# PSUM accumulation of the split float32 product in the FFN up-projection

A Trainium2 kernel in Tile, reviewed for correctness before it was run.

## The reference

~~~python
import jax, jax.numpy as jnp
from jax import lax
import numpy as np
D_MODEL = 2048
BATCH = 1
SEQ = 256
DEPTH = 1
D_CONV = D_MODEL // 2
CONV_GROUPS = 8
CONV_K = 31
D_SGU = D_MODEL // 2
SGU_GROUPS = 8
SGU_HEAD = D_SGU // SGU_GROUPS
CHUNK = 128
D_FF = 5632
FFN_K = 3
N_MOD = 6
D_IN = 2 * D_CONV + 2 * D_SGU + 2 * D_MODEL
EPS = 1e-6
kernel_name = "hybrid_conformer_gmlp_convffn_adaln"
def rms_norm(x, g):
    xf = x.astype(jnp.float32)
    y = xf * lax.rsqrt(jnp.mean(xf * xf, axis=-1, keepdims=True) + EPS)
    return (y * g.astype(jnp.float32)).astype(x.dtype)
def layer_norm(x, g, b):
    xf = x.astype(jnp.float32)
    mu = jnp.mean(xf, axis=-1, keepdims=True)
    var = jnp.mean(jnp.square(xf - mu), axis=-1, keepdims=True)
    y = (xf - mu) * lax.rsqrt(var + EPS)
    return (y * g.astype(jnp.float32) + b.astype(jnp.float32)).astype(x.dtype)
def causal_dwconv(x, w, b):
    k, ch = w.shape
    y = lax.conv_general_dilated(
        x, w.astype(x.dtype)[:, None, :], window_strides=(1,), padding=[(k - 1, 0)],
        dimension_numbers=("NWC", "WIO", "NWC"), feature_group_count=ch)
    return y + b.astype(x.dtype)
def setup_inputs(seed: int = 0) -> dict:
    key = jax.random.key(seed)
    ks = jax.random.split(key, 24)
    L, D = DEPTH, D_MODEL
    n = lambda k, shape, s: jax.random.normal(k, shape, jnp.float32) * s
    return {
        "x": n(ks[0], (BATCH, SEQ, D), 1.0),
        "c": n(ks[1], (BATCH, D), 1.0),
        "w_ada": n(ks[2], (L, D, N_MOD * D), 0.5 * D ** -0.5),
        "b_ada": n(ks[3], (L, N_MOD * D), 0.01),
        "norm1_g": 1.0 + n(ks[4], (L, D), 0.02),
        "w_in": n(ks[5], (L, D, D_IN), D ** -0.5),
        "b_in": n(ks[6], (L, D_IN), 0.01),
        "conv_dw_w": n(ks[7], (L, CONV_K, D_CONV), CONV_K ** -0.5),
        "conv_dw_b": n(ks[8], (L, D_CONV), 0.01),
        "conv_ln_g": 1.0 + n(ks[9], (L, D_CONV), 0.02),
        "conv_ln_b": n(ks[10], (L, D_CONV), 0.01),
        "w_conv_out": n(ks[11], (L, D_CONV, D), D_CONV ** -0.5),
        "sgu_ln_g": 1.0 + n(ks[12], (L, D_SGU), 0.02),
        "sgu_ln_b": n(ks[13], (L, D_SGU), 0.01),
        "w_spatial": n(ks[14], (L, SGU_GROUPS, CHUNK, CHUNK), CHUNK ** -0.5),
        "b_spatial": 1.0 + n(ks[15], (L, SGU_GROUPS, CHUNK), 0.01),
        "w_sgu_out": n(ks[16], (L, D_SGU, D), D_SGU ** -0.5),
        "w_out": n(ks[17], (L, D, D), D ** -0.5),
        "norm2_g": 1.0 + n(ks[18], (L, D), 0.02),
        "w_up": n(ks[19], (L, D, 2 * D_FF), D ** -0.5),
        "ffn_dw_w": n(ks[20], (L, FFN_K, 2 * D_FF), FFN_K ** -0.5),
        "ffn_dw_b": n(ks[21], (L, 2 * D_FF), 0.01),
        "w_down": n(ks[22], (L, D_FF, D), D_FF ** -0.5),
        "final_g": 1.0 + n(ks[23], (D,), 0.02),
    }
def reference(x, c, w_ada, b_ada, norm1_g, w_in, b_in, conv_dw_w, conv_dw_b, conv_ln_g,
              conv_ln_b, w_conv_out, sgu_ln_g, sgu_ln_b, w_spatial, b_spatial, w_sgu_out,
              w_out, norm2_g, w_up, ffn_dw_w, ffn_dw_b, w_down, final_g):
    B, S, D = x.shape
    n_chunks = S // CHUNK
    causal_mask = jnp.tril(jnp.ones((CHUNK, CHUNK), dtype=x.dtype))
    c_act = jax.nn.silu(c)
    for l in range(DEPTH):
        mod = (c_act @ w_ada[l] + b_ada[l])[:, None, :]
        shift1, scale1, gate1, shift2, scale2, gate2 = jnp.split(mod, N_MOD, axis=-1)
        h = rms_norm(x, norm1_g[l]) * (1.0 + scale1) + shift1
        proj = h @ w_in[l] + b_in[l]
        a_in, s_in, gates = jnp.split(proj, [2 * D_CONV, 2 * D_CONV + 2 * D_SGU], axis=-1)
        a_val, a_gate = jnp.split(a_in, 2, axis=-1)
        a = a_val * jax.nn.sigmoid(a_gate)
        a = causal_dwconv(a, conv_dw_w[l], conv_dw_b[l])
        a = jax.nn.silu(layer_norm(a, conv_ln_g[l], conv_ln_b[l]))
        y_a = a @ w_conv_out[l]
        z = jax.nn.gelu(s_in, approximate=False)
        u, v = jnp.split(z, 2, axis=-1)
        v = layer_norm(v, sgu_ln_g[l], sgu_ln_b[l])
        v = v.reshape(B, n_chunks, CHUNK, SGU_GROUPS, SGU_HEAD)
        ws = w_spatial[l] * causal_mask
        v = jnp.einsum("gts,bnsgc->bntgc", ws, v) + b_spatial[l].T[:, :, None]
        y_b = (u * v.reshape(B, S, D_SGU)) @ w_sgu_out[l]
        g_a, g_b = jnp.split(gates, 2, axis=-1)
        merged = jax.nn.sigmoid(g_a) * y_a + jax.nn.sigmoid(g_b) * y_b
        x = x + gate1 * (merged @ w_out[l])
        h = rms_norm(x, norm2_g[l]) * (1.0 + scale2) + shift2
        up = causal_dwconv(h @ w_up[l], ffn_dw_w[l], ffn_dw_b[l])
        val, gt = jnp.split(up, 2, axis=-1)
        x = x + gate2 * ((jax.nn.silu(gt) * val) @ w_down[l])
    return rms_norm(x, final_g)
_first_inputs = setup_inputs
def setup_inputs(seed=0):
    import zlib
    import numpy as np
    out = dict(_first_inputs(seed))
    spreads = {}
    factors = {'b_ada': 5.306,
     'norm1_g': 8.0,
     'b_in': 22.381,
     'conv_dw_b': 188.77,
     'conv_ln_g': 200.0,
     'conv_ln_b': 200.0,
     'sgu_ln_g': 200.0,
     'sgu_ln_b': 200.0,
     'b_spatial': 200.0,
     'norm2_g': 64.0,
     'ffn_dw_b': 139.823,
     'final_g': 23.204}
    for name, (base, spread) in spreads.items():
        noise = np.random.default_rng([zlib.crc32(name.encode()), seed]).standard_normal(out[name].shape)
        drawn = base * np.exp(spread * noise) if base else spread * noise
        out[name] = __import__('jax').numpy.asarray(drawn.astype(out[name].dtype))
    for name, factor in factors.items():
        out[name] = (out[name] * factor).astype(out[name].dtype)
    return out
_narrow_inputs = setup_inputs
def setup_inputs(seed=0):
    out = dict(_narrow_inputs(seed))
    wider = {'conv_ln_g': 12.0,
     'conv_ln_b': 12.0,
     'sgu_ln_g': 4.35,
     'sgu_ln_b': 8.15,
     'b_spatial': 5.86,
     'final_g': 3.19}
    for name, times in wider.items():
        mean = out[name].mean()
        out[name] = (mean + times * (out[name] - mean)).astype(out[name].dtype)
    return out
_drawn_inputs = setup_inputs
def setup_inputs(seed=0):
    import zlib
    import numpy as np
    out = dict(_drawn_inputs(seed))
    spreads = {}
    factors = {'conv_ln_b': 3.615}
    for name, (base, spread) in spreads.items():
        noise = np.random.default_rng([zlib.crc32(name.encode()), seed]).standard_normal(out[name].shape)
        drawn = base * np.exp(spread * noise) if base else spread * noise
        out[name] = __import__('jax').numpy.asarray(drawn.astype(out[name].dtype))
    for name, factor in factors.items():
        out[name] = (out[name] * factor).astype(out[name].dtype)
    return out
~~~

## The kernel before

This version passed the check below.

~~~python
from contextlib import ExitStack
import numpy as np
import concourse.bass as bass
import concourse.tile as tile
from concourse import mybir
from concourse.masks import make_identity
from concourse._compat import with_exitstack
F32 = mybir.dt.float32
F32R = mybir.dt.float32r
AF = mybir.ActivationFunctionType
ALU = mybir.AluOpType
AX = mybir.AxisListType
PSUM = bass.MemoryType.PSUM
P = 128
D = 2048
S = 256
NT = S // P
KT = D // P
DC = 1024
DS = 1024
G = 8
CK = 31
DFF = 5632
NF = DFF // P
EPS = 1e-6
SEG = 24
SHARES = dict(v=(1.19, 0.72), a=(1.12, 0.62), u=(1.08, 0.63), g=(1.06, 0.51), so=(1.11, 0.55), co=(1.06, 0.0), wo=(0.88, 0.0), up=(0.96, 0.0))
ACT_TAPS = range(6, CK, 6)
LOOK = 2
CP_BUFS = 2
NV = 2
AFTER_K = 1
HURRY = 200
RAW_BUFS = 4
HI_BUFS = 3
PADS = dict(T0=384)
C_C = 0
C_G1 = C_C + KT
C_BADA = C_G1 + KT
C_BIN = C_BADA + 6 * KT
C_CW = C_BIN + 64
C_CB = C_CW + 8 * CK
C_LG = C_CB + 8
C_LB = C_LG + 8
C_SG = C_LB + 8
C_SB = C_SG + 8
C_G2 = C_SB + 8
C_FW = C_G2 + KT
C_FB = C_FW + 3 * 2 * NF
NCOL = C_FB + 2 * NF
J_AV, J_AG, J_U, J_V, J_GA, J_GB = 0, 8, 16, 24, 32, 48
@with_exitstack
def trunk(ctx, tc, xin, cvec, rows, wada, wa0, wa1, wv, wu, wg, wso, wco, wsT, wout, wup0, wup, wdn, out):
    nc = tc.nc
    ctx.enter_context(nc.allow_low_precision(reason="exact two-part split of float32 operands"))
    big = ctx.enter_context(tc.tile_pool(name="big", bufs=1))
    wp = ctx.enter_context(tc.tile_pool(name="wp", bufs=1))
    keep = ctx.enter_context(tc.tile_pool(name="keep", bufs=1))
    tp = ctx.enter_context(tc.tile_pool(name="tp", bufs=2))
    pp = ctx.enter_context(tc.tile_pool(name="pp", bufs=8, space=PSUM))
    def psum(name="ps"):
        return pp.tile([P, 512], F32, tag="ps", name=name)
    pads = dict(PADS)
    def place(shape, dt, tag, name):
        if pads.get(tag):
            pad = big.tile([P, pads.pop(tag) // 4], F32, tag=f"pad{tag}", name=f"pad{tag}")
            nc.gpsimd.memset(pad, 0.0)
        return big.tile(shape, dt, tag=tag, name=name)
    def slot(i, shape, name, dt=F32):
        return place(shape, dt, f"T{i}", name)
    def t1(name, n=S):
        return tp.tile([P, n], F32, tag="t1", name=name, bufs=7)
    def t2(name):
        return tp.tile([P, 512], F32, tag="t2", name=name, bufs=4)
    def small(n, name):
        return tp.tile([P, n], F32, tag=f"sm{n}", name=name, bufs=4)
    cv = keep.tile([P, NCOL], F32, tag="cv", name="cv")
    nc.sync.dma_start(out=cv, in_=cvec)
    xs = [slot(t, [P, D], f"xs{t}") for t in range(NT)]
    for t in range(NT):
        nc.sync.dma_start(out=xs[t], in_=xin[:, t, :])
    ident = keep.tile([P, P], F32, tag="ident", name="ident")
    make_identity(nc, ident)
    ones = keep.tile([P, P], F32, tag="ones", name="ones")
    nc.gpsimd.memset(ones, 1.0)
    lnones = keep.tile([P, P], F32, tag="lnones", name="lnones")
    nc.gpsimd.memset(lnones, 1.0 / DC)
    mhalf = keep.tile([P, NT], F32, tag="mhalf", name="mhalf")
    nc.gpsimd.memset(mhalf, -0.5)
    def bcast_cols(dst, cols, n, name):
        ps = psum(f"bc{name}")
        for i in range(n):
            nc.tensor.transpose(ps[:, i * P:(i + 1) * P], cols[:, i:i + 1].broadcast_to([P, P]), ident)
        nc.scalar.copy(dst, ps[:, :n * P])
    def rsqrt(dst, v, name):
        n = v.shape[1]
        r0 = small(n, f"r0{name}")
        nc.gpsimd.tensor_tensor(r0, v, mhalf[:, :n], op=ALU.pow)
        t = small(n, f"rt{name}")
        nc.vector.tensor_tensor(t, r0, r0, op=ALU.mult)
        nc.vector.scalar_tensor_tensor(t, t, -0.5, v, op0=ALU.mult, op1=ALU.mult)
        nc.vector.scalar_tensor_tensor(dst, t, 1.5, r0, op0=ALU.add, op1=ALU.mult)
    def rms_rstd(ss, name):
        n = ss.shape[1]
        v = small(n, f"v{name}")
        nc.vector.tensor_reduce(v, ss, axis=AX.X, op=ALU.add)
        nc.vector.tensor_scalar(v, v, 1.0 / D, EPS, op0=ALU.mult, op1=ALU.add)
        r = small(n, f"r{name}")
        rsqrt(r, v, name)
        return r
    last = {}
    def split(hi, lo, src):
        nc.scalar.activation(hi, src, AF.Copy)
        return nc.vector.tensor_tensor(lo, src, hi.bitcast(F32), op=ALU.subtract)
    def load_raw(src, name):
        n = src.shape[-1]
        raw = wp.tile([P, 2048], F32, tag="raw", name=f"raw_{name}", bufs=RAW_BUFS)[:, :n]
        nc.sync.dma_start(out=raw, in_=src)
        return raw
    def load_split(src, name, places=None):
        raw = load_raw(src, name)
        if places is None:
            hi = wp.tile([P, 2048], F32R, tag="hi", name=f"hi_{name}", bufs=HI_BUFS)
            lo = wp.tile([P, 2048], F32R, tag="lo", name=f"lo_{name}", bufs=HI_BUFS)
        else:
            hi, lo = places[:, 0, :], places[:, 1, :]
        last["split"] = split(hi, lo, raw)
        return [(hi[:, h * 1024:(h + 1) * 1024], lo[:, h * 1024:(h + 1) * 1024]) for h in range(2)]
    def mm3(ps, wH, wL, aH, aL, start, stop, **kw):
        nc.tensor.matmul(ps, wH, aH, start=start, stop=False, **kw)
        nc.tensor.matmul(ps, wH, aL, start=False, stop=False, **kw)
        nc.tensor.matmul(ps, wL, aH, start=False, stop=stop, **kw)
    def mm3a(ps, aH, aL, wH, wL, start, stop, **kw):
        nc.tensor.matmul(ps, aH, wH, start=start, stop=False, **kw)
        nc.tensor.matmul(ps, aH, wL, start=False, stop=False, **kw)
        nc.tensor.matmul(ps, aL, wH, start=False, stop=stop, **kw)
    cact = keep.tile([P, KT], F32, tag="cact", name="cact")
    nc.scalar.activation(cact, cv[:, C_C:C_C + KT], AF.Sigmoid)
    nc.vector.tensor_tensor(cact, cact, cv[:, C_C:C_C + KT], op=ALU.mult)
    cbc = place([P, D], F32, "cbc", "cbc")
    for q in range(4):
        bcast_cols(cbc[:, q * 512:(q + 1) * 512], cact[:, 4 * q:4 * q + 4], 4, f"c{q}")
    def ada_block(which, j, dst):
        w = wp.tile([P, 2048], F32, tag="raw", name=f"ada{which}_{j}", bufs=RAW_BUFS)
        nc.sync.dma_start(out=w, in_=wada[which, j])
        nc.vector.scalar_tensor_tensor(w, w, 1.0, cbc, op0=ALU.mult, op1=ALU.mult, accum_out=dst)
    def ada_cols(which):
        return keep.tile([P, KT], F32, tag=f"mod{which}", name=f"mod{which}")
    def bada(which, a=0, b=KT):
        return cv[:, C_BADA + which * KT + a:C_BADA + which * KT + b]
    def sumsq(src, acc, name):
        jk = t2(f"jk{name}")
        return nc.scalar.activation(jk, src, AF.Square, accum_out=acc)
    def transposes(x, xT, q, name):
        for k2 in range(2 * q, 2 * q + 2):
            ps = psum(f"tr{name}{k2}")
            for kk in range(2):
                for t in range(NT):
                    k = 2 * k2 + kk
                    nc.tensor.transpose(ps[:, (kk * NT + t) * P:(kk * NT + t + 1) * P], x[t][:, k * P:(k + 1) * P], ident)
            nc.scalar.copy(xT[k2 // 4][:, 2 * (k2 % 4):2 * (k2 % 4) + 2, :], ps)
    xT = [slot(2 + i, [P, 8, S], f"xT{i}") for i in range(2)]
    ss1 = tp.tile([P, NT, 4], F32, tag="ss", name="ss1")
    for t in range(NT):
        for q in range(4):
            sumsq(xs[t][:, q * 512:(q + 1) * 512], ss1[:, t, q:q + 1], f"1{t}{q}")
    for q in range(4):
        transposes(xs, xT, q, "x")
    rrow = keep.tile([P, S], F32, tag="rrow", name="rrow1", bufs=1)
    bcast_cols(rrow, rms_rstd(ss1, "1"), NT, "r1")
    def make_h(hH, hL, src, gs, sh, rrow, name):
        h = t1(f"h{name}")
        nc.vector.scalar_tensor_tensor(h, src, gs, rrow, op0=ALU.mult, op1=ALU.mult)
        nc.scalar.activation(hH, h, AF.Identity, bias=sh)
        return nc.vector.scalar_tensor_tensor(hL, h, sh, hH.bitcast(F32), op0=ALU.add, op1=ALU.subtract)
    hH = place([P, KT, S], F32R, "hH", "hH")
    hL = place([P, KT, S], F32R, "hL", "hL")
    pa = [psum(f"pa{j}") for j in range(4)] + [psum(f"pv0{j}") for j in range(NV // 2)]
    sc1, sh1 = ada_cols(1), ada_cols(0)
    bsc1 = keep.tile([P, KT], F32, tag="bsc1", name="bsc1")
    nc.vector.tensor_scalar_add(bsc1, bada(1), 1.0)
    gab4 = [slot(i, [P, 4, 2 * S], f"gab{i}") for i in (0, 1, 2, 4)]
    gab = [gab4[j // 4][:, j % 4, :] for j in range(KT)]
    def gate_half(j, kh):
        ps = psum(f"pg{kh}{j}")
        parts = load_split(wg[kh, j], f"g{kh}{j}")
        for half in range(2):
            hi, lo = parts[half]
            for kk in range(8):
                k = 8 * kh + kk
                cs = slice(kk * P, (kk + 1) * P)
                mm3(ps[:, half * S:(half + 1) * S], hi[:, cs], lo[:, cs], hH[:, k, :], hL[:, k, :], kk == 0, kk == 7)
        return ps
    for k in range(KT):
        c = slice(k, k + 1)
        ada_block(1, k, sc1[:, c])
        ada_block(0, k, sh1[:, c])
        gs, sh = small(1, f"gs{k}"), small(1, f"sh{k}")
        nc.vector.scalar_tensor_tensor(gs, sc1[:, c], bsc1[:, c], cv[:, C_G1 + k:C_G1 + k + 1], op0=ALU.add, op1=ALU.mult)
        nc.vector.tensor_tensor(sh, sh1[:, c], bada(0, k, k + 1), op=ALU.add)
        make_h(hH[:, k, :], hL[:, k, :], xT[k // 8][:, k % 8, :], gs, sh, rrow, k)
        n0 = wa0.shape[-1]
        raw = load_raw(wa0[k], f"a{k}")
        hi = wp.tile([P, 2048], F32R, tag="hi", name=f"hi_a{k}", bufs=HI_BUFS)[:, :n0]
        lo = wp.tile([P, 2048], F32R, tag="lo", name=f"lo_a{k}", bufs=HI_BUFS)[:, :n0]
        split(hi, lo, raw)
        for j in range(4 + NV // 2):
            for half in range(2):
                cs = slice((2 * j + half) * P, (2 * j + half + 1) * P)
                mm3(pa[j][:, half * S:(half + 1) * S], hi[:, cs], lo[:, cs], hH[:, k, :], hL[:, k, :],
                    k == 0 and half == 0, k == KT - 1, skip_group_check=True)
        if k >= 8:
            for j in (2 * (k - 8), 2 * (k - 8) + 1):
                ps = gate_half(j, 0)
                nc.scalar.copy(gab[j], ps)
    bg = {"conv": [], "ada": []}
    credit = {"conv": 0.0, "ada": 0.0}
    def pump(phase, pe, dve):
        fill, share = SHARES[phase]
        us = fill * pe - dve
        if not (bg["conv"] and bg["ada"]):
            share = 1.0 if bg["conv"] else 0.0
        for key, part in (("conv", us * share), ("ada", us * (1 - share))):
            credit[key] += part
            while bg[key] and credit[key] >= bg[key][0][0]:
                cost, f = bg[key].pop(0)
                credit[key] -= cost
                f()
            if not bg[key]:
                credit[key] = 0.0
    def drain(key):
        while bg[key]:
            bg[key].pop(0)[1]()
    apad = place([P, 9216 // 4], F32, "apad", "apad")[:, :8 * (S + CK - 1)].rearrange("p (j s) -> p j s", j=8)
    nc.gpsimd.memset(apad[:, :, 0:CK - 1], 0.0)
    ycf = slot(3, [P, 8, S], "yc")
    def glu(j, ps):
        sg = t1(f"sg{j}")
        nc.scalar.activation(sg, ps[:, S:2 * S], AF.Sigmoid, bias=cv[:, C_BIN + J_AG + j:C_BIN + J_AG + j + 1])
        nc.vector.scalar_tensor_tensor(apad[:, j, CK - 1:], ps[:, 0:S], cv[:, C_BIN + J_AV + j:C_BIN + J_AV + j + 1], sg,
                                       op0=ALU.add, op1=ALU.mult)
    def conv_tap(j, k):
        w0 = C_CW + j * CK
        src = apad[:, j, k:k + S]
        if k == 0:
            nc.scalar.activation(ycf[:, j, :], src, AF.Identity, scale=cv[:, w0:w0 + 1], bias=cv[:, C_CB + j:C_CB + j + 1])
        else:
            nc.vector.scalar_tensor_tensor(ycf[:, j, :], src, cv[:, w0 + k:w0 + k + 1], ycf[:, j, :], op0=ALU.mult, op1=ALU.add)
    def queue_conv(j2):
        ready = {}
        def products(k):
            if k in ACT_TAPS:
                ready[k] = t = tp.tile([P, 2, S], F32, tag="cp", name=f"cp{j2}_{k}", bufs=CP_BUFS)
                for i in range(2):
                    w = C_CW + (2 * j2 + i) * CK + k
                    nc.scalar.activation(t[:, i, :], apad[:, 2 * j2 + i, k:k + S], AF.Copy, scale=cv[:, w:w + 1])
        for k in range(CK):
            def f(k=k):
                products(k + LOOK)
                if k in ready:
                    y = ycf[:, 2 * j2:2 * j2 + 2, :]
                    nc.vector.tensor_tensor(y, y, ready.pop(k), op=ALU.add)
                else:
                    conv_tap(2 * j2, k)
                    conv_tap(2 * j2 + 1, k)
            bg["conv"].append((0.0 if k == 0 else 0.6 if k in ACT_TAPS else 0.68, f))
    def ln_steps():
        def s1():
            pm = psum("lnm")
            for j in range(8):
                nc.tensor.matmul(pm[:, :S], lnones, ycf[:, j, :], start=(j == 0), stop=(j == 7))
            nc.scalar.copy(mrow, pm[:, :S])
        def s2(h):
            nc.vector.tensor_tensor(ycf[:, 4 * h:4 * h + 4, :], ycf[:, 4 * h:4 * h + 4, :], mrow.unsqueeze(1).broadcast_to([P, 4, S]), op=ALU.subtract)
        def s3():
            pq = st["pq"] = psum("lnv")
            for j in range(8):
                sq = t1(f"sq{j}")
                nc.scalar.activation(sq, ycf[:, j, :], AF.Square)
                nc.tensor.matmul(pq[:, :S], lnones, sq, start=(j == 0), stop=(j == 7))
        def s5():
            pq, vv = st["pq"], st["vv"]
            for t in range(NT):
                jk = tp.tile([P, P], F32, tag="jkd", name=f"jkd{t}")
                nc.vector.scalar_tensor_tensor(jk, pq[:, t * P:(t + 1) * P], 1.0, ident, op0=ALU.mult, op1=ALU.mult, accum_out=vv[:, t:t + 1])
            nc.vector.tensor_scalar_add(vv, vv, EPS)
            rsqrt(st["rr"], vv, "c")
        def s6():
            bcast_cols(crow, st["rr"], NT, "cr")
        def s4(h):
            nc.vector.tensor_tensor(ycf[:, 4 * h:4 * h + 4, :], ycf[:, 4 * h:4 * h + 4, :], crow.unsqueeze(1).broadcast_to([P, 4, S]), op=ALU.mult)
        mrow = tp.tile([P, S], F32, tag="mrow", name="mrow", bufs=1)
        crow = tp.tile([P, S], F32, tag="crow", name="crow", bufs=1)
        st = {"vv": tp.tile([P, NT], F32, tag="lnvv", name="lnvv", bufs=1), "rr": tp.tile([P, NT], F32, tag="lnrr", name="lnrr", bufs=1)}
        return [(0.0, s1), (1.1, lambda: s2(0)), (1.1, lambda: s2(1)), (0.0, s3), (3.0, s5), (3.0, s6), (1.1, lambda: s4(0)), (1.1, lambda: s4(1))]
    g1c, sh2, sc2, g2c = ada_cols(2), ada_cols(3), ada_cols(4), ada_cols(5)
    def ada_bias(which, dst):
        nc.vector.tensor_tensor(dst, dst, bada(which), op=ALU.add)
    def gate_rows(which, cols, name, tag):
        g = place([P, D], F32, tag, name)
        ada_bias(which, cols)
        for q in range(4):
            bcast_cols(g[:, q * 512:(q + 1) * 512], cols[:, 4 * q:4 * q + 4], 4, f"{name}{q}")
        return g
    for which, dst in ((2, g1c), (4, sc2), (3, sh2)):
        for j in range(KT):
            bg["ada"].append((2.25, lambda which=which, dst=dst, j=j: ada_block(which, j, dst[:, j:j + 1])))
    def mm_tile(ps, parts, aH, aL, kts=KT):
        for k in range(kts):
            hi, lo = parts[k // 8]
            cs = slice((k % 8) * P, (k % 8 + 1) * P)
            mm3(ps, hi[:, cs], lo[:, cs], aH[:, k, :], aL[:, k, :], k == 0, k == kts - 1)
    for j in range(4):
        glu(j, pa[j])
    queue_conv(0)
    queue_conv(1)
    sp = slot(6, [P, 2, 1024], "sp")
    nc.sync.dma_start(out=sp[:, 0, :], in_=wsT)
    nc.sync.dma_start(out=sp[:, 1, :], in_=rows[0:1, :].broadcast_to([P, 1024]))
    nc.gpsimd.affine_select(out=sp[:, 0, :].rearrange("s (g t) -> s g t", g=G), in_=sp[:, 0, :].rearrange("s (g t) -> s g t", g=G),
                            compare_op=ALU.is_ge, fill=0.0, base=0, pattern=[[0, G], [1, P]], channel_multiplier=-1)
    pv = [[psum(f"pv{t}{c}") for c in range(2)] for t in range(NT)]
    v = slot(7, [P, NT, DS], "v")
    st6 = tp.tile([P, NT, 2, 6], F32, tag="st6", name="st6", bufs=1)
    def v_turn(j, vt):
        for t in range(NT):
            nc.tensor.transpose(pv[t][j // 4][:, (j % 4) * P:(j % 4 + 1) * P], vt[:, t * P:(t + 1) * P], ident)
        if j % 4 == 3:
            for t in range(NT):
                nc.vector.bn_stats(st6[:, t, j // 4, :], pv[t][j // 4])
    turns = []
    for j in range(8):
        if j < NV:
            ps = pa[4 + j // 2][:, (j % 2) * S:(j % 2 + 1) * S]
        else:
            ps = psum(f"pvc{j}")[:, :S]
            mm_tile(ps, load_split(wv[j - NV], f"v{j}"), hH, hL)
        vt = t1(f"vt{j}")
        nc.scalar.activation(vt, ps, AF.Gelu, bias=cv[:, C_BIN + J_V + j:C_BIN + J_V + j + 1])
        while turns:
            turns.pop(0)()
        turns.append(lambda j=j, vt=vt: v_turn(j, vt))
        if j >= NV:
            pump("v", 5.15, 2.9)
    vmf = []
    def v_steps():
        mv = tp.tile([P, NT, 2], F32, tag="mv", name="mv")
        vr, rv, nm = small(NT, "vr"), small(NT, "rv"), small(NT, "nm")
        def stats():
            for t in range(NT):
                nc.vector.bn_aggr(mv[:, t, :], st6[:, t, :, :])
                nc.vector.tensor_scalar_add(vr[:, t:t + 1], mv[:, t, 1:2], EPS)
            rsqrt(rv, vr, "v")
            for t in range(NT):
                nc.vector.scalar_tensor_tensor(nm[:, t:t + 1], mv[:, t, 0:1], -1.0, rv[:, t:t + 1], op0=ALU.mult, op1=ALU.mult)
        def norm():
            for t in range(NT):
                for c in range(2):
                    nc.scalar.activation(v[:, t, c * 512:(c + 1) * 512], pv[t][c], AF.Identity, scale=rv[:, t:t + 1], bias=nm[:, t:t + 1])
        def bias(g4):
            rs = psum(f"rs{g4}")
            nc.tensor.matmul(rs, ones, sp[:, 0, g4 * 512:(g4 + 1) * 512], start=True, stop=True)
            for g in range(4 * g4, 4 * g4 + 4):
                gs = slice(g * P, (g + 1) * P)
                nc.vector.scalar_tensor_tensor(sp[:, 1, gs], rs[:, (g % 4) * P:(g % 4 + 1) * P], cv[:, C_SB + g:C_SB + g + 1], sp[:, 1, gs],
                                               op0=ALU.mult, op1=ALU.add)
        def mix(t, g4):
            if not vmf:
                vmf.append(slot(5, [P, G, S], "vm"))
            pm = psum(f"pm{t}{g4}")
            for g in range(4 * g4, 4 * g4 + 4):
                gs, ps = slice(g * P, (g + 1) * P), slice((g % 4) * P, (g % 4 + 1) * P)
                nc.tensor.matmul(pm[:, ps], v[:, t, gs], sp[:, 0, gs], start=True, stop=True)
            for g in range(4 * g4, 4 * g4 + 4):
                gs, ps = slice(g * P, (g + 1) * P), slice((g % 4) * P, (g % 4 + 1) * P)
                nc.vector.scalar_tensor_tensor(vmf[0][:, g, t * P:(t + 1) * P], pm[:, ps], cv[:, C_SG + g:C_SG + g + 1], sp[:, 1, gs],
                                               op0=ALU.mult, op1=ALU.add)
        return [turns.pop(0), lambda: (bias(0), bias(1)), stats, norm] + [lambda t=t, g4=g4: mix(t, g4) for g4 in range(2) for t in range(NT)]
    vsteps = v_steps()
    for j in range(4, 8):
        ps = psum(f"pa{j}")
        for half in range(2):
            mm_tile(ps[:, half * S:(half + 1) * S], load_split(wa1[2 * (j - 4) + half], f"a1{j}{half}"), hH, hL)
            if vsteps:
                vsteps.pop(0)()
            pump("a", 5.15, 3.1)
        glu(j, ps)
        if j % 2:
            queue_conv(j // 2)
    def hurried(f):
        def g():
            with tc.high_priority(offset=HURRY):
                f()
        return g
    bg["conv"] += [(c, hurried(f)) for c, f in ln_steps()]
    uv = vmf[0]
    for j in range(8):
        ps = psum(f"pu{j}")
        mm_tile(ps[:, :S], load_split(wu[j], f"u{j}"), hH, hL)
        u = t1(f"u{j}")
        nc.scalar.activation(u, ps[:, :S], AF.Gelu, bias=cv[:, C_BIN + J_U + j:C_BIN + J_U + j + 1])
        nc.vector.tensor_tensor(uv[:, j, :], u, uv[:, j, :], op=ALU.mult)
        pump("u", 5.15, 2.65)
    for j in range(KT):
        ps = gate_half(j, 1)
        nc.vector.tensor_tensor(gab[j], gab[j], ps, op=ALU.add)
        pump("g", 5.15, 2.9)
        for half, jj in ((0, J_GA + j), (1, J_GB + j)):
            nc.scalar.activation(gab[j][:, half * S:(half + 1) * S], gab[j][:, half * S:(half + 1) * S], AF.Sigmoid,
                                 bias=cv[:, C_BIN + jj:C_BIN + jj + 1])
    for j2 in range(8):
        raw = load_raw(wso[j2], f"so{j2}")
        ps = psum(f"pso{j2}")
        for half in range(2):
            for k in range(8):
                c0 = half * 1024 + k * P
                nc.tensor.matmul(ps[:, half * S:(half + 1) * S], raw[:, c0:c0 + P], uv[:, k, :], start=(k == 0), stop=(k == 7))
        for half in range(2):
            j = 2 * j2 + half
            nc.vector.tensor_tensor(gab[j][:, S:2 * S], gab[j][:, S:2 * S], ps[:, half * S:(half + 1) * S], op=ALU.mult)
        pump("so", 6.9, 0.7)
    drain("conv")
    aH = place([P, 8, S], F32R, "apad", "aH")
    aL = slot(6, [P, 8, S], "aL", F32R)
    for j in range(8):
        nc.scalar.activation(ycf[:, j, :], ycf[:, j, :], AF.Silu, scale=cv[:, C_LG + j:C_LG + j + 1], bias=cv[:, C_LB + j:C_LB + j + 1])
        if j % 4 == 3:
            hs = slice(j - 3, j + 1)
            split(aH[:, hs, :], aL[:, hs, :], ycf[:, hs, :])
    mH = place([P, KT, S], F32R, "hH", "mH")
    mL = place([P, KT, S], F32R, "hL", "mL")
    for j2 in range(8):
        parts = load_split(wco[j2], f"co{j2}")
        ps = psum(f"pco{j2}")
        for half in range(2):
            mm_tile(ps[:, half * S:(half + 1) * S], parts[half:half + 1], aH, aL, 8)
        for half in range(2):
            j = 2 * j2 + half
            m = t1(f"m{j}")
            nc.vector.tensor_tensor(m, gab[j][:, 0:S], ps[:, half * S:(half + 1) * S], op=ALU.mult)
            nc.vector.tensor_tensor(m, m, gab[j][:, S:2 * S], op=ALU.add)
            split(mH[:, j, :], mL[:, j, :], m)
        pump("co", 5.15, 4.3)
    x2 = [slot(7, [P, D], "x20"), slot(3, [P, D], "x21")]
    for t in range(NT):
        nc.sync.dma_start(out=x2[t], in_=xin[:, t, :])
    later = []
    def proj_T(blk, groups, aHf, aLf, gate, after, rate, pref, apart=False):
        groups = list(groups)
        def block(ps, g, parts, ts, first, last):
            for kk in range(4):
                k = 4 * g + kk
                hi, lo = parts[kk // 2]
                cs = slice((kk % 2) * 512, (kk % 2 + 1) * 512)
                for t in ts:
                    tk = slice(t * P, (t + 1) * P)
                    mm3a(ps[t], aHf(k)[:, tk], aLf(k)[:, tk], hi[:, cs], lo[:, cs], first and kk == 0, last and kk == 3)
        def residual(ps, c, t):
            cs = slice(c * 512, (c + 1) * 512)
            tm = t2(f"res{pref}{c}{t}")
            with tc.high_priority(offset=HURRY):
                nc.vector.tensor_tensor(tm, ps[t], gate()[:, cs], op=ALU.mult)
                nc.vector.tensor_tensor(x2[t][:, cs], x2[t][:, cs], tm, op=ALU.add)
                after(c, t, cs)
        for c in range(4):
            ps = [psum(f"po{pref}{c}{t}") for t in range(NT)]
            if apart and c == 3:
                kept = {}
                for gi, g in enumerate(groups):
                    places = place([P, 2, 2048], F32R, ("hH", "hL")[gi], f"kept{gi}") if gi < 2 else None
                    kept[g] = load_split(blk(c, g), f"{pref}{c}_{g}", places)
                    block(ps, g, kept[g], [0], gi == 0, gi == len(groups) - 1)
                residual(ps, c, 0)
                order = groups[:-3:-1] + groups[:2] + groups[2:-2]
                for gi, g in enumerate(order):
                    parts = kept[g] if gi < 4 else load_split(blk(c, g), f"{pref}{c}_{g}again")
                    block(ps, g, parts, [1], gi == 0, gi == len(order) - 1)
                residual(ps, c, 1)
                break
            for gi, g in enumerate(groups):
                parts = load_split(blk(c, g), f"{pref}{c}_{g}")
                at_end = gi == len(groups) - 1
                for ts in ([0], [1]) if at_end else ([0, 1],):
                    block(ps, g, parts, ts, gi == 0, at_end)
                if rate:
                    pump("wo", 5.15, rate)
                if gi == 0:
                    while later:
                        later.pop(0)()
            with ExitStack() as behind:
                if c == 3 and pref == "wo":
                    up0.append(load_split(wup0[0], "up00"))
                    behind.enter_context(tc.issue_after(last["split"].ins))
                for t in range(NT):
                    residual(ps, c, t)
    up0 = []
    ss2 = tp.tile([P, NT, 4], F32, tag="ss", name="ss2")
    x2T = [slot(i, [P, 8, S], f"x2T{i}") for i in range(2)]
    gate1 = {}
    def get_gate1():
        if not gate1:
            gate1["g"] = gate_rows(2, g1c, "gate1", "T2")
        return gate1["g"]
    def after_out(c, t, cs):
        last["act"] = sumsq(x2[t][:, cs], ss2[:, t, c:c + 1], f"2{c}{t}")
        if t == NT - 1:
            later.append(lambda: transposes(x2, x2T, c, "y"))
    while len(bg["ada"]) > 2 * KT:
        bg["ada"].pop(0)[1]()
    proj_T(lambda c, g: wout[c, g], range(4), lambda k: mH[:, k, :], lambda k: mL[:, k, :], get_gate1, after_out, 2.9, "wo")
    drain("ada")
    rrow2 = keep.tile([P, S], F32, tag="rrow", name="rrow2", bufs=1)
    gs2 = keep.tile([P, KT], F32, tag="gs2", name="gs2")
    ada_bias(4, sc2)
    ada_bias(3, sh2)
    nc.vector.scalar_tensor_tensor(gs2, sc2, 1.0, cv[:, C_G2:C_G2 + KT], op0=ALU.add, op1=ALU.mult)
    with tc.high_priority(offset=HURRY):
        bcast_cols(rrow2, rms_rstd(ss2, "2"), NT, "r2")
    while later:
        later.pop(0)()
    h2 = [place([P, 8, 2, S], F32R, tag, f"h2{tag}") for tag in ("hH", "hL")]
    def h2_of(k):
        return h2[k // 8][:, k % 8, :, :]
    def make_h2(k):
        return make_h(h2_of(k)[:, 0, :], h2_of(k)[:, 1, :], x2T[k // 8][:, k % 8, :], gs2[:, k:k + 1], sh2[:, k:k + 1], rrow2, f"2{k}")
    for j in range(KT):
        bg["ada"].append((2.25, lambda j=j: ada_block(5, j, g2c[:, j:j + 1])))
    gate2 = {}
    def get_gate2():
        if not gate2:
            gate2["g"] = gate_rows(5, g2c, "gate2", "cbc")
        return gate2["g"]
    fslots = (2, 4, 5, 6, 0, 1)
    fH, fL = {}, {}
    def mm_up(ps, hi, lo, k):
        hk = h2_of(k)
        nc.tensor.matmul(ps, hi, hk.rearrange("p a s -> p (a s)"), start=(k == 0), stop=(k == KT - 1), skip_group_check=True)
        nc.tensor.matmul(ps[:, :S], lo, hk[:, 0, :], start=False, stop=(k == KT - 1), skip_group_check=True)
    def up_sum(dst, ps, jj):
        w0 = C_FW + 3 * jj
        pl = t1(f"pl{jj}")
        nc.scalar.copy(pl, ps[:, S:])
        nc.vector.tensor_tensor(pl, pl, ps[:, :S], op=ALU.add)
        nc.scalar.activation(dst, pl, AF.Identity, scale=cv[:, w0 + 2:w0 + 3], bias=cv[:, C_FB + jj:C_FB + jj + 1])
        nc.vector.scalar_tensor_tensor(dst[:, 1:], pl[:, :S - 1], cv[:, w0 + 1:w0 + 2], dst[:, 1:], op0=ALU.mult, op1=ALU.add)
        nc.vector.scalar_tensor_tensor(dst[:, 2:], pl[:, :S - 2], cv[:, w0:w0 + 1], dst[:, 2:], op0=ALU.mult, op1=ALU.add)
    def up_f(p, ps):
        yv = t2(f"yv{p}").rearrange("p (h s) -> p h s", h=2)
        for half in range(2):
            up_sum(yv[:, half, :], ps[half], p + half * NF)
        sl = t1(f"sl{p}")
        nc.scalar.activation(sl, yv[:, 1, :], AF.Silu)
        f = t1(f"f{p}")
        nc.vector.tensor_tensor(f, yv[:, 0, :], sl, op=ALU.mult)
        if p % 4 == 0:
            ft = slot(fslots[(p // 4) % 6], [P, 4, 2, S], f"f{p}", F32R)
            for q in range(4):
                fH[p + q], fL[p + q] = ft[:, q, 0, :], ft[:, q, 1, :]
        split(fH[p], fL[p], f)
    def up(p):
        ps = [psum(f"pup{p}{half}") for half in range(2)]
        for half in range(2):
            parts = load_split(wup[2 * (p - 2) + half], f"up{p}{half}")
            for k in range(KT):
                hi, lo = parts[k // 8]
                cs = slice((k % 8) * P, (k % 8 + 1) * P)
                mm_up(ps[half], hi[:, cs], lo[:, cs], k)
        up_f(p, ps)
        pump("up", 10.3, 7.6)
    def up_first():
        ps = [psum(f"pup0{i}") for i in range(4)]
        for k4 in range(4):
            with ExitStack() as behind:
                if k4 >= 1:
                    behind.enter_context(tc.issue_after(last["dve"].ins))
                if k4 >= 2:
                    behind.enter_context(tc.issue_after(last["act"].ins))
                parts = load_split(wup0[k4], f"up0{k4}") if k4 else up0[0]
            for kk in range(4):
                k = 4 * k4 + kk
                i = make_h2(k)
                if k <= AFTER_K:
                    last["dve"] = i
                hi, lo = parts[kk // 2]
                for i in range(4):
                    cs = slice(((kk % 2) * 4 + i) * P, ((kk % 2) * 4 + i + 1) * P)
                    mm_up(ps[i], hi[:, cs], lo[:, cs], k)
        for p in range(2):
            up_f(p, ps[2 * p:2 * p + 2])
    def down(groups, after, pref, apart=False):
        proj_T(lambda c, g: wdn[c, g], groups, lambda k: fH[k], lambda k: fL[k], get_gate2, after, 0, pref, apart)
    up_first()
    for p in range(2, SEG):
        up(p)
    drain("ada")
    fg = place([P, D], F32, "apad", "fg")
    nc.sync.dma_start(out=fg, in_=rows[1:3, :].rearrange("a b -> (a b)").unsqueeze(0).broadcast_to([P, D]))
    down(range(SEG // 4), lambda c, t, cs: None, "d0")
    for p in range(SEG, NF):
        up(p)
    ss3 = tp.tile([P, NT, 4], F32, tag="ss", name="ss3")
    def after_down(c, t, cs):
        sumsq(x2[t][:, cs], ss3[:, t, c:c + 1], f"3{c}{t}")
        if c < 3:
            nc.vector.tensor_tensor(x2[t][:, cs], x2[t][:, cs], fg[:, cs], op=ALU.mult)
            return
        r3 = rms_rstd(ss3[:, t:t + 1, :], f"3{t}")
        nc.vector.scalar_tensor_tensor(x2[t][:, cs], x2[t][:, cs], r3, fg[:, cs], op0=ALU.mult, op1=ALU.mult)
        nc.scalar.activation(x2[t][:, :512], x2[t][:, :512], AF.Copy, scale=r3)
        nc.vector.tensor_scalar_mul(x2[t][:, 1024:1536], x2[t][:, 1024:1536], r3)
        nc.scalar.activation(x2[t][:, 512:1024], x2[t][:, 512:1024], AF.Copy, scale=r3)
        nc.sync.dma_start(out=out[t * P:(t + 1) * P, 1024:], in_=x2[t][:, 1024:])
        nc.sync.dma_start(out=out[t * P:(t + 1) * P, :1024], in_=x2[t][:, :1024])
    down(range(SEG // 4, NF // 4), after_down, "d1", True)
def _cols(a):
    return a.reshape(-1, P).T
def _ctiles(w, cols):
    kt = w.shape[0] // P
    v = w.reshape(kt, P, w.shape[1] // P, P)
    return np.stack([v[:, :, j, :].transpose(1, 0, 2).reshape(P, kt * P) for j in cols])
def _ttiles(w):
    kg = w.shape[0] // (4 * P)
    v = w.reshape(kg, 4, P, w.shape[1] // 512, 512)
    return v.transpose(3, 0, 2, 1, 4).reshape(w.shape[1] // 512, kg, P, 4 * 512)
def _layout(i):
    w_in = i["w_in"][0]
    xin = i["x"][0].reshape(NT, P, D).transpose(1, 0, 2)
    cw = i["conv_dw_w"][0].reshape(CK, 8, P).transpose(2, 1, 0).reshape(P, 8 * CK)
    fw = i["ffn_dw_w"][0].reshape(3, 2 * NF, P).transpose(2, 1, 0).reshape(P, 3 * 2 * NF)
    cvec = np.concatenate([
        _cols(i["c"][0]), _cols(i["norm1_g"][0]), _cols(i["b_ada"][0]), _cols(i["b_in"][0]), cw, _cols(i["conv_dw_b"][0]),
        _cols(i["conv_ln_g"][0]), _cols(i["conv_ln_b"][0]), _cols(i["sgu_ln_g"][0]), _cols(i["sgu_ln_b"][0]), _cols(i["norm2_g"][0]), fw, _cols(i["ffn_dw_b"][0])], axis=1)
    rows = np.concatenate([i["b_spatial"][0].reshape(-1), i["final_g"]]).reshape(3, 1024)
    wada = i["w_ada"][0].T.reshape(6, KT, P, D)
    t = w_in.reshape(KT, P, 64, P)
    aorder = [x for j in range(8) for x in (J_AV + j, J_AG + j)]
    wa0 = np.stack([t[:, :, x] for x in aorder[:8] + list(range(J_V, J_V + NV))], axis=2).reshape(KT, P, (8 + NV) * P)
    wa1 = _ctiles(w_in, aorder[8:])
    wv = _ctiles(w_in, range(J_V + NV, J_V + 8))
    wu = _ctiles(w_in, range(J_U, J_U + 8))
    wg = _ctiles(w_in, [x for j in range(16) for x in (J_GA + j, J_GB + j)]).reshape(16, 2, P, 2, 1024)
    wg = wg.transpose(3, 0, 2, 1, 4).reshape(2, 16, P, 2048)
    wso, wco = (_ctiles(i[n][0], range(16)).reshape(8, 2, P, 1024).transpose(0, 2, 1, 3).reshape(8, P, 2048) for n in ("w_sgu_out", "w_conv_out"))
    wsT = i["w_spatial"][0].transpose(2, 0, 1).reshape(P, G * P)
    wup = _ctiles(i["w_up"][0], [x for p in range(2, NF) for x in (p, p + NF)])
    tu = i["w_up"][0].reshape(KT, P, 2 * NF, P)
    wup0 = np.stack([tu[:, :, x] for x in (0, NF, 1, NF + 1)], axis=2).reshape(4, 4, P, 512).transpose(0, 2, 1, 3).reshape(4, P, 2048)
    return [xin, cvec, rows, wada, wa0, wa1, wv, wu, wg, wso, wco, wsT, _ttiles(i["w_out"][0]), wup0, wup, _ttiles(i["w_down"][0])]
def kernel(**inputs):
    import concourse.bacc as bacc
    from concourse.bass_utils import run_bass_kernel_spmd
    nc = bacc.Bacc("TRN2", target_bir_lowering=False, num_devices=1, dynamic_dma_scratch_size=1024)
    arrays, args = {}, []
    for n, a in enumerate(_layout({k: np.asarray(v) for k, v in inputs.items()})):
        a = np.ascontiguousarray(a)
        arrays[f"in_{n}"] = a
        args.append(nc.dram_tensor(f"in_{n}", a.shape, F32, kind="ExternalInput").ap())
    args.append(nc.dram_tensor("out", (S, D), F32, kind="ExternalOutput").ap())
    with tile.TileContext(nc) as tc:
        trunk(tc, *args)
    r = run_bass_kernel_spmd(nc, [arrays], core_ids=[0])
    return r.results[0]["out"].reshape(1, S, D)
~~~

## The change

The up-projection multiplies each high weight part by both parts of the activation in a single 512-column matmul, then multiplies the low weight part by the high activation part. This version sends both 256-column halves of the wide matmul to the same 256 PSUM columns through a broadcast output pattern, so the TensorEngine adds the two partial products itself. `up_sum` then needs only one ScalarE copy of `ps[:, :S]` out of PSUM, and one VectorE add per half tile disappears from the FFN loop.

~~~diff
--- before.py
+++ after.py
@@ -533,15 +533,14 @@
     fslots = (2, 4, 5, 6, 0, 1)
     fH, fL = {}, {}
     def mm_up(ps, hi, lo, k):
         hk = h2_of(k)
-        nc.tensor.matmul(ps, hi, hk.rearrange("p a s -> p (a s)"), start=(k == 0), stop=(k == KT - 1), skip_group_check=True)
+        nc.tensor.matmul(ps[:, :S].unsqueeze(1).broadcast_to([P, 2, S]), hi, hk, start=(k == 0), stop=False, skip_group_check=True)
         nc.tensor.matmul(ps[:, :S], lo, hk[:, 0, :], start=False, stop=(k == KT - 1), skip_group_check=True)
     def up_sum(dst, ps, jj):
         w0 = C_FW + 3 * jj
         pl = t1(f"pl{jj}")
-        nc.scalar.copy(pl, ps[:, S:])
-        nc.vector.tensor_tensor(pl, pl, ps[:, :S], op=ALU.add)
+        nc.scalar.copy(pl, ps[:, :S])
         nc.scalar.activation(dst, pl, AF.Identity, scale=cv[:, w0 + 2:w0 + 3], bias=cv[:, C_FB + jj:C_FB + jj + 1])
         nc.vector.scalar_tensor_tensor(dst[:, 1:], pl[:, :S - 1], cv[:, w0 + 1:w0 + 2], dst[:, 1:], op0=ALU.mult, op1=ALU.add)
         nc.vector.scalar_tensor_tensor(dst[:, 2:], pl[:, :S - 2], cv[:, w0:w0 + 1], dst[:, 2:], op0=ALU.mult, op1=ALU.add)
     def up_f(p, ps):
~~~

## The check

The check is the build for the chip, then a run in the instruction-level simulator with its race detector on. The run must end, and the outputs must be finite and agree with the reference within bounds. The ways it can end:

A. it passes
B. a data race: two accesses to the same memory (SBUF, PSUM or DRAM) that nothing orders, a PSUM bank conflict among them
C. a semaphore race: a wait that different increments can meet, or an increment or clear that is not ordered with a wait and can change what the wait sees
D. deadlock or hang: instructions wait on each other for ever, whether the build finds the cycle, the simulator stops, or the run times out
E. NaN or inf turns up in an output or on the way
F. wrong values: finite, but they differ from the reference by more than the check allows
G. a read of memory that was never written or still holds another tile's data, or an access out of bounds
H. the build refuses the kernel: no space, an operand or instruction that the hardware rules do not allow, or a check of the builder such as low-precision accumulation
I. the chip stops the program with an error

## The review, before the run

**The broadcast output (least trusted).** The changed matmul writes `ps[:, :S].unsqueeze(1).broadcast_to([P, 2, S])`, a pattern whose middle dim has step 0 and count 2.
- The moving operand `hk` is `[P, 2, S]`: `hk[:, 0]` is the high part of h2 and `hk[:, 1]` the low part.
- Stream columns 0..255 carry hi·hH and columns 256..511 carry hi·hL. Column s and column 256+s name the same PSUM word.
- The result is right only if the second visit adds to the first visit of the same instruction.

**Trip k = 0.** Here `start=(k == 0)` is true. The Trainium skill's PSUM page says a `first_mm` matmul clears the bank's written-bits, then sets them for its output elements while overwriting the data.
- Read literally, both visits overwrite. hi·hL then replaces hi·hH for the first 128 of 2048 contraction rows.
- That loses 1/16 of the variance of `up`, an error near 25% of its rms.
- Only a model that clears first and then tests the bit per streamed element gives the right sum.

**Trips k = 1..15.** `start` is False and the bits are set.
- Word-by-word processing adds both visits.
- An evaluator that reads the old output as one array, adds a 512-column result and stores it back keeps only the last visit, old + hi·hL.
- Then hi·hH, the whole leading term, vanishes on every trip. What remains is hi·hL + lo·hH, the small correction terms.
- No line of the kernel establishes sequential addition. Everywhere else a zero-step broadcast is only a read: `mrow.unsqueeze(1).broadcast_to([P, 4, S])`, `cols[:, i:i + 1].broadcast_to([P, P])`.

**Would the bound hide it?** No. `norm2_g` is scaled by 64, so `up` is large, and `silu(gt) * val` feeds `w_down` and dominates `x2`. `final_g` scaling cannot cancel a changed direction. The values stay finite.

**Build rules.** Output and moving sizes agree: 2·256 = 512, within one bank. The partition dim is intact with 128 rows. Strides fit a 3-D pattern. A builder or verifier could still refuse a repeated output element, since a repeated write is unusual; nothing shown states such a rule.

**Checked and found safe**
- Stop flags: the wide matmul has `stop=False`. The lo matmul follows on the same columns with `stop=(k == KT - 1)`, so the group closes on the last instruction. `skip_group_check=True` stays on both.
- Uninitialised PSUM: columns S..2S are no longer written. `up_sum` reads only `ps[:, :S]`, and the old read of `ps[:, S:]` is gone.
- Banks: each `psum()` tile is `[P, 512]` F32, one bank. `up_first` holds four and `up` holds two, of eight. No second group shares a bank.
- Ordering: TensorE to ScalarE through `ps`, and ScalarE to VectorE through `pl`, are tile dependencies that Tile synchronises. The two visits are in one instruction, so no cross-engine race arises.
- Slots: `pl` is still a `t1` tile with 7 buffers, and `yv`, `sl`, `f` are unchanged. One VectorE accessor is removed, so no new slot cycle.
- Layout: `h2_of(k)` is `[P, 2, S]`, and `hk[:, 0, :]` is still the high part for the lo matmul.
- The `up_first` path uses the same `mm_up`, so all 44 pairs of tiles are affected alike.
- `pump("up", 10.3, 7.6)` keeps the old VectorE estimate. That affects only scheduling, and `drain("ada")` still empties the queue.
- Numerics, if accumulation works: fp32 adds in another order, harmless.

The doubt is confined to the repeated destination. A passing result needs both a streamed read-modify-write and a start flag that does not overwrite the second visit.

Chances: A 26%, B 2%, C 1%, D 1%, E 1%, F 52%, G 2%, H 14%, I 1%.

Forecast: F

## The result

The version was refused by the build.

~~~text
AssertionError: Matmult output 0 (pup00_6044): the access pattern [[512, 128], [0, 2], [1, 256]] ([step, count] pairs, steps in elements) names some elements more than once. No semaphore wait can go between two writes of one instruction, and bass does not define which of them stays (an accumulating DMA loses additions). Name each element once, or split the instruction into several, each waiting for the one before to complete.
  line 659, in kernel: trunk(tc, *args)
  line 591, in trunk: up_first()
  line 586, in up_first: mm_up(ps[i], hi[:, cs], lo[:, cs], k)
  line 537, in mm_up: nc.tensor.matmul(ps[:, :S].unsqueeze(1).broadcast_to([P, 2, S]), hi, hk, start=(k == 0), stop=False, skip_group_check=True)
~~~

## The repair

A later version passed the same check. Against the failing version:

~~~diff
--- before.py
+++ after.py
@@ -34,6 +34,7 @@
 RAW_BUFS = 4
 HI_BUFS = 3
 PADS = dict(T0=384)
+H_AT, H2_AT = 64, 320
 C_C = 0
 C_G1 = C_C + KT
 C_BADA = C_G1 + KT
@@ -66,6 +67,12 @@
             pad = big.tile([P, pads.pop(tag) // 4], F32, tag=f"pad{tag}", name=f"pad{tag}")
             nc.gpsimd.memset(pad, 0.0)
         return big.tile(shape, dt, tag=tag, name=name)
+    def pair(names, by, inner=(S,)):
+        t = place([P, 8192 + 128], F32R, "hh", "_".join(names))
+        two = [t[:, by // 4 + i * 4096:by // 4 + (i + 1) * 4096] for i in range(2)]
+        if len(inner) == 1:
+            return [x.rearrange("p (a b) -> p a b", b=inner[0]) for x in two]
+        return [x.rearrange("p (a b c) -> p a b c", b=inner[0], c=inner[1]) for x in two]
     def slot(i, shape, name, dt=F32):
         return place(shape, dt, f"T{i}", name)
     def t1(name, n=S):
@@ -173,8 +180,7 @@
         nc.vector.scalar_tensor_tensor(h, src, gs, rrow, op0=ALU.mult, op1=ALU.mult)
         nc.scalar.activation(hH, h, AF.Identity, bias=sh)
         return nc.vector.scalar_tensor_tensor(hL, h, sh, hH.bitcast(F32), op0=ALU.add, op1=ALU.subtract)
-    hH = place([P, KT, S], F32R, "hH", "hH")
-    hL = place([P, KT, S], F32R, "hL", "hL")
+    hH, hL = pair(("hH", "hL"), H_AT)
     pa = [psum(f"pa{j}") for j in range(4)] + [psum(f"pv0{j}") for j in range(NV // 2)]
     sc1, sh1 = ada_cols(1), ada_cols(0)
     bsc1 = keep.tile([P, KT], F32, tag="bsc1", name="bsc1")
@@ -427,8 +433,7 @@
         if j % 4 == 3:
             hs = slice(j - 3, j + 1)
             split(aH[:, hs, :], aL[:, hs, :], ycf[:, hs, :])
-    mH = place([P, KT, S], F32R, "hH", "mH")
-    mL = place([P, KT, S], F32R, "hL", "mL")
+    mH, mL = pair(("mH", "mL"), 0)
     for j2 in range(8):
         parts = load_split(wco[j2], f"co{j2}")
         ps = psum(f"pco{j2}")
@@ -466,8 +471,9 @@
             ps = [psum(f"po{pref}{c}{t}") for t in range(NT)]
             if apart and c == 3:
                 kept = {}
+                room = pair(("kept0", "kept1"), 0, (2048,))
                 for gi, g in enumerate(groups):
-                    places = place([P, 2, 2048], F32R, ("hH", "hL")[gi], f"kept{gi}") if gi < 2 else None
+                    places = room[gi] if gi < 2 else None
                     kept[g] = load_split(blk(c, g), f"{pref}{c}_{g}", places)
                     block(ps, g, kept[g], [0], gi == 0, gi == len(groups) - 1)
                 residual(ps, c, 0)
@@ -518,7 +524,7 @@
         bcast_cols(rrow2, rms_rstd(ss2, "2"), NT, "r2")
     while later:
         later.pop(0)()
-    h2 = [place([P, 8, 2, S], F32R, tag, f"h2{tag}") for tag in ("hH", "hL")]
+    h2 = pair(("h2a", "h2b"), H2_AT, (2, S))
     def h2_of(k):
         return h2[k // 8][:, k % 8, :, :]
     def make_h2(k):
@@ -532,14 +538,18 @@
         return gate2["g"]
     fslots = (2, 4, 5, 6, 0, 1)
     fH, fL = {}, {}
+    def mm_up_hi(ps, hi, k):
+        nc.tensor.matmul(ps, hi, h2_of(k).rearrange("p a s -> p (a s)"), start=(k == 0), stop=(k == KT - 1), skip_group_check=True)
+    def mm_up_lo(ps, lo, k):
+        nc.tensor.matmul(ps[:, :S], lo, h2_of(k)[:, 0, :], start=False, stop=(k == KT - 1), skip_group_check=True)
     def mm_up(ps, hi, lo, k):
-        hk = h2_of(k)
-        nc.tensor.matmul(ps[:, :S].unsqueeze(1).broadcast_to([P, 2, S]), hi, hk, start=(k == 0), stop=False, skip_group_check=True)
-        nc.tensor.matmul(ps[:, :S], lo, hk[:, 0, :], start=False, stop=(k == KT - 1), skip_group_check=True)
+        mm_up_hi(ps, hi, k)
+        mm_up_lo(ps, lo, k)
     def up_sum(dst, ps, jj):
         w0 = C_FW + 3 * jj
         pl = t1(f"pl{jj}")
-        nc.scalar.copy(pl, ps[:, :S])
+        nc.scalar.copy(pl, ps[:, S:])
+        nc.vector.tensor_tensor(pl, pl, ps[:, :S], op=ALU.add)
         nc.scalar.activation(dst, pl, AF.Identity, scale=cv[:, w0 + 2:w0 + 3], bias=cv[:, C_FB + jj:C_FB + jj + 1])
         nc.vector.scalar_tensor_tensor(dst[:, 1:], pl[:, :S - 1], cv[:, w0 + 1:w0 + 2], dst[:, 1:], op0=ALU.mult, op1=ALU.add)
         nc.vector.scalar_tensor_tensor(dst[:, 2:], pl[:, :S - 2], cv[:, w0:w0 + 1], dst[:, 2:], op0=ALU.mult, op1=ALU.add)
@@ -560,10 +570,11 @@
         ps = [psum(f"pup{p}{half}") for half in range(2)]
         for half in range(2):
             parts = load_split(wup[2 * (p - 2) + half], f"up{p}{half}")
-            for k in range(KT):
-                hi, lo = parts[k // 8]
-                cs = slice((k % 8) * P, (k % 8 + 1) * P)
-                mm_up(ps[half], hi[:, cs], lo[:, cs], k)
+            for kh in range(2):
+                hi, lo = parts[kh]
+                for part, mm in ((hi, mm_up_hi), (lo, mm_up_lo)):
+                    for kk in range(8):
+                        mm(ps[half], part[:, kk * P:(kk + 1) * P], 8 * kh + kk)
         up_f(p, ps)
         pump("up", 10.3, 7.6)
     def up_first():
~~~

## Which parts matter

Each of these was run through the same check:

- only the part of the repair at lines 37 to 37 (from `C_C = 0`) of the failing version: was refused by the build, as before
- only the part of the repair at lines 535 to 538 (from `def mm_up(ps, hi, lo, k):`) of the failing version: passed the check

## Why

**The fault.** The build refuses the output operand of one matmul in `mm_up`:

`nc.tensor.matmul(ps[:, :S].unsqueeze(1).broadcast_to([P, 2, S]), hi, hk, start=(k == 0), stop=False, skip_group_check=True)`

`ps` is a `[P, 512]` F32 tile, so its row step is 512. The slice `ps[:, :S]` gives 256 columns of step 1. `unsqueeze(1).broadcast_to([P, 2, S])` inserts a dim of step 0 and count 2.

The result is the pattern that the message prints: `[[512, 128], [0, 2], [1, 256]]`. It lists 2 × 256 = 512 output elements per partition, but only 256 distinct ones. Column s and column 256 + s of the stream name the same PSUM word.

The builder rejects a matmul output that names an element twice. Its reason is that no semaphore wait can go between two writes of one instruction, and that bass does not define which write stays. The shape agreement (512 moving columns, one bank) does not matter to this rule.

**Where it fires.** `up_first()` runs before any `up(p)`. Its first `mm_up` call has `k4 = 0`, `kk = 0` and weight tile 0, whose PSUM tile is named `pup00` by `psum(f"pup0{i}")`. The message names that tile. The pattern is the same for every k, so the start flag plays no part. Nothing was simulated, so neither the accumulation nor the values were ever tested.

**What the repair does.** The part at lines 535 to 538 restores `h2_of(k).rearrange("p a s -> p (a s)")` streamed into the whole of `ps`. Each of the 512 columns is then named once. That part alone passed the check, so it removes the refusal by removing the repeated destination. The part at line 37, the constants `H_AT, H2_AT = 64, 320`, was refused as before.

The `pair` placement of `hH`, `hL`, `mH`, `mL`, `kept` and `h2`, and the hi-then-lo loop order in `up`, are not needed for the cure.

**The `up_sum` lines are a separate matter.** They lie after line 538 in the failing version. If the named range is exact, the run of that part kept `nc.scalar.copy(pl, ps[:, :S])`. On that reading hi·hL was computed into `ps[:, S:]` and never read.

It still passed, so on that reading the check tolerated losing that correction in the up-projection. hL is only what remains of h after its high part: `make_h` subtracts `hH.bitcast(F32)`. To keep the intended product, the copy of `ps[:, S:]` and the add of `ps[:, :S]` must come back as well. With both restored, the up-projection arithmetic is that of the kernel before, which passed.

**Not settled.** No run shows what the TensorEngine, or the simulator, would have done with two visits to one word, on the first trip or on later ones. How far dropping hi·hL moves the output is not shown either.

## On a chip

Nothing shown settles it: the build stopped before any program existed, and the tool message says that bass does not define which of the two writes stays. The Trainium skill's "PSUM — Partial Sum Buffer" page says a `first_mm` matmul overwrites its outputs and a later one adds where the written-bit is set, but it does not describe one instruction that visits the same word twice.

## The review in hindsight

The review named the right line and called it the least trusted, but chose F over H (52% against 14%). What went wrong is the small weight given to "A builder or verifier could still refuse a repeated output element, since a repeated write is unusual; nothing shown states such a rule." It was left there, and the weight went to how an engine or evaluator would add the two visits. That question arises only after a build that accepts the operand.

There was a close hint. The Trainium skill's "DMA: Bandwidth & Descriptors" page rules out a destination that names an element more than once, with a step of 0 as one example, because no semaphore wait can go between two writes of one DMA. It speaks of DMA only, but the reasoning fits any single instruction.

The review reached the same fact and filed it as safe: "The two visits are in one instruction, so no cross-engine race arises." Nothing shows that claim about engines to be wrong, but being in one instruction is the reason the builder gives: no semaphore wait can go between the two writes.

Its remark that zero-step broadcasts elsewhere in the kernel are only reads was correct, and it was a sign that pointed to this operand. The estimate of a 25% error was never put to a run.

## What to carry to other kernels

When a change puts `broadcast_to` on an output operand, multiply the counts of the pattern and compare with the number of distinct elements. If a write names an element twice, expect this builder to refuse the matmul, even when the shapes match and the engine can accumulate. Ask first whether the operand is legal, and only then what values it would give. A passing check after a partial repair does not prove that a small correction term is still being read, so trace the reader of every column that is written.
